# A change to a kernel

A Trainium2 kernel in Tile. Each change is traced through the code before it is run; then its result is given, and at the end why.

## The inputs

From the reference program:

~~~python
D_MODEL = 1024
BATCH = 1
SEQ = 256
DEPTH = 1
HEAD_DIM = 64
SB_HEADS = 8
DIL_GROUPS = ((128, 1), (512, 4), (2048, 16))
DIL_HEADS_PER_GROUP = 4
N_DIL_GROUPS = len(DIL_GROUPS)
DIL_HEADS = DIL_HEADS_PER_GROUP * N_DIL_GROUPS
SB_WIDTH = SB_HEADS * HEAD_DIM
DIL_WIDTH = DIL_HEADS * HEAD_DIM
DIL_OUT_WIDTH = DIL_HEADS_PER_GROUP * HEAD_DIM
IN_COLS = 3 * SB_WIDTH + 3 * DIL_WIDTH + 2 * D_MODEL
Q_BLOCK = 128
ROPE_THETA = 10000.0
PEER_HEADS = 8
PEER_NKEYS = 128
PEER_EXPERTS = PEER_NKEYS * PEER_NKEYS
PEER_QDIM = 256
PEER_HALF = PEER_QDIM // 2
PEER_TOPK = 16
PEER_TOKEN_CHUNK = 128
N_MOD = 6
EPS = 1e-6
PLE_DIM = 256
SGU_CHUNK = 128
SGU_GROUPS = 8
SGU_WIDTH = D_MODEL
SGU_GROUP_DIM = SGU_WIDTH // SGU_GROUPS
ATT_HEADS = 16
ATT_WIDTH = ATT_HEADS * HEAD_DIM
MOBA_BLOCK = 256
MOBA_TOPK = 3
Q_CHUNK = 64
REL_BUCKETS = 32
REL_MAX_DIST = 1024
D_FF = 4 * D_MODEL
SPLITS = (SGU_WIDTH, SGU_WIDTH, ATT_WIDTH, ATT_WIDTH, ATT_WIDTH, D_MODEL, D_MODEL)
def setup_inputs(seed=0):
    out = dict(first_inputs(seed))
    for name, value in second_inputs(seed + 1).items():
        if name != "x":
            out[name + "_2"] = value
    return out
def setup_inputs(seed=0):
    import zlib
    import numpy as np
    out = dict(_drawn_inputs(seed))
    spreads = {}
    factors = {'b_ada': 5.446,
     'g_mix': 8.0,
     'g_ffn': 6.124,
     'ln_v_g_2': 4.943,
     'ln_v_b_2': 8.0,
     'norm_ple_g_2': 26.278}
    for name, (base, spread) in spreads.items():
        noise = np.random.default_rng([zlib.crc32(name.encode()), seed]).standard_normal(out[name].shape)
        drawn = base * np.exp(spread * noise) if base else spread * noise
        out[name] = __import__('jax').numpy.asarray(drawn.astype(out[name].dtype))
    for name, factor in factors.items():
        out[name] = (out[name] * factor).astype(out[name].dtype)
    return out
~~~

## The kernel

This version passes the check below. Parts that the changes do not touch are left out, as marked.

~~~python
import math
from contextlib import ExitStack
import numpy as np
import concourse.bass as bass
import concourse.tile as tile
from concourse import mybir
from concourse._compat import with_exitstack
F32 = mybir.dt.float32
F32R = mybir.dt.float32r
F16 = mybir.dt.float16
U32 = mybir.dt.uint32
AF = mybir.ActivationFunctionType
OP = mybir.AluOpType
AX = mybir.AxisListType
PSUM = bass.MemoryType.PSUM
DRAM = bass.MemoryType.DRAM
P = 128
T = 256
D = 1024
KD = D // P
# ... lines 21 to 35 left out
TB = 16
WSCALE = 2.0 ** 14
class Stream:
    def __init__(self, nc, raw, hl, items):
        self.nc, self.raw, self.hl, self.items = nc, raw, hl, items
        self.tiles = {}
# ... lines 42 to 44 left out
        self.lo_pool = 0.0
# ... lines 46 to 50 left out
            t = self.raw.tile([P, 2048], F32, name="wraw")
# ... lines 52 to 59 left out
            hi = self.hl.tile([P, 2048], F32R, name="whi")
# ... lines 61 to 80 left out
    def ahead(self, n):
        while len(self.ready) < self.taken + n and self.nproc < len(self.items):
            self.process()
    def until(self, pred):
        while not pred():
            self.process()
@with_exitstack
def block_kernel(ctx: ExitStack, tc: tile.TileContext, A, out, tap=lambda *a: None):
    nc = tc.nc
    ctx.enter_context(tc.manual_schedule())
    const = ctx.enter_context(tc.tile_pool(name="const", bufs=1))
    raw = ctx.enter_context(tc.tile_pool(name="raw", bufs=RAW_BUFS))
    hlp = ctx.enter_context(tc.tile_pool(name="hl", bufs=HL_BUFS))
    psA = ctx.enter_context(tc.tile_pool(name="psA", bufs=2, space=PSUM))
    dram = ctx.enter_context(tc.tile_pool(name="dram", bufs=1, space=DRAM))
# ... lines 96 to 102 left out
    nc.sync.dma_start(vec, A["vec"])
    xT = const.tile([P, KD, T], F32, name="xT")
    nc.scalar.dma_start(xT, A["x"])
    cst = const.tile([P, NCONST], F32, name="cst")
    ones = const.tile([P, P], F32, name="ones")
    nc.vector.memset(ones, 1.0)
    ident = cst[:, C_ID:C_ID + P]
    def col(name, k=0, n=1):
        i = VEC[name] * KD + k
        return vec[:, i:i + n]
    modc = const.tile([P, 6 * KD], F32, name="modc")
    gfm = const.tile([P, KD], F32, name="gfm")
    nc.vector.tensor_mul(gfm, col("g_final", 0, KD), col("norm_mix", 0, KD))
    gsc = const.tile([P, 2 * KD], F32, name="gsc")
    scol = const.tile([P, KD], F32, name="scol")
    act_set(SET_EXP)
    nc.scalar.activation(scol, col("c", 0, KD), AF.Tanh, scale=0.5)
# ... lines 120 to 155 stand in the diff
            mains.append(("w", A[name][i], name))
    def add_at(name, i):
        mains.append(("w", A[name][i], name))
    add("w_in", 19)
    add("sbo", 2)
    for i in range(19, 23):
        add_at("w_in", i)
    add("dilo", 1)
    add("w_out", 4)
    add("pq", 8)
# ... lines 166 to 172 left out
    add("w_in2", 28)
    add("w_out2", 4)
    add_at("ff1", 0)
    for i in range(16):
        if i + 1 < 16:
            add_at("ff1", i + 1)
        add_at("ff2", i)
    add("ple", 1)
    add("gate", 4)
    items = ada[:8]
# ... lines 183 to 189 stand in the diff
    def rel_table(rp):
        if True:
            rb = rp.tile([32, 16], F32, name="rb")
            nc.gpsimd.dma_start(rb, A["rel"])
            oh = rp.tile([32, 2, 384], F32, name="ohr")
            nc.gpsimd.dma_start(oh, A["ohrel"])
            ps = psA.tile([P, 2, T], F32, name="mm")
            pv = ps.rearrange("p a b -> p (a b)")
            nc.tensor.matmul(pv[:16, 0:384], rb, oh[:, 0, :], start=True, stop=True)
            v = rp.tile([16, 384], F32, name="relv")
            nc.vector.tensor_add(v, pv[:16, 0:384], oh[:16, 1, :])
            relrow = dram.tile([16, 384], F32, name="relrow")
            nc.gpsimd.dma_start(relrow, v)
            nc.gpsimd.dma_start(spread, bass.AP(tensor=relrow.tensor, offset=relrow.offset,
                                                ap=[[384, 16], [0, P], [1, 384]]))
    def mm3(ps, pairs):
        n = len(pairs)
        for i, (lh, ll, rh, rl) in enumerate(pairs):
# ... lines 208 to 231 stand in the diff
        return ps
    def accumulate(acc, hi, lo, ah, al, first, last):
        hv, lv = (x.rearrange("p (i d) -> p i d", i=2) for x in (hi, lo))
        for d, i in ([(d, i) for d in range(8) for i in range(2)] if last else
                     [(d, i) for i in range(2) for d in range(8)]):
            ps = acc[d // 2][:, d % 2, :]
            c = slice(d * P, (d + 1) * P)
            nc.tensor.matmul(ps, hv[:, i, c], ah[:, i, :], start=first and i == 0 and d % 2 == 0, stop=False,
                             skip_group_check=True)
            nc.tensor.matmul(ps, hv[:, i, c], al[:, i, :], start=False, stop=False, skip_group_check=True)
            nc.tensor.matmul(ps, lv[:, i, c], ah[:, i, :], start=False, stop=last and i == 1, skip_group_check=True)
    def split(pool, src, shape, tag, bufs=None):
        kw = {} if bufs is None else {"bufs": bufs}
        hi = pool.tile(shape, F32R, name=tag + "h", **kw)
        lo = pool.tile(shape, F32R, name=tag + "l", **kw)
        nc.scalar.copy(hi, src)
        nc.vector.tensor_sub(lo, src, hi)
# ... lines 249 to 261 stand in the diff
    rA, rB = rv[:, 0, :], rv[:, 1, :]
    def rsqrt(pool, v, r):
        act_set(SET_LN)
        y = pool.tile([P, T], F32, name="ny")
        nc.scalar.activation(y, v, AF.Ln)
        nc.scalar.activation(y, y, AF.Exp, scale=-0.5)
        t = pool.tile([P, T], F32, name="nt")
        nc.vector.tensor_mul(t, y, y)
        nc.vector.tensor_mul(t, t, v)
        nc.vector.tensor_scalar(t, t, -0.5, 1.5, op0=OP.mult, op1=OP.add)
        nc.vector.tensor_mul(r, y, t)
    def rstd(pool, ps, r):
        v = pool.tile([P, T], F32, name="nv")
        nc.vector.tensor_scalar(v, ps, 1.0 / D, EPS, op0=OP.mult, op1=OP.add)
        rsqrt(pool, v, r)
    def new_h():
        return hpool.tile([P, KD, T], F32R, name="hh"), hpool.tile([P, KD, T], F32R, name="hlo")
    def scaled(h, k, src, g):
        nc.scalar.activation(h[0][:, k, :], src[:, k, :], AF.Identity, scale=g[:, k:k + 1])
        nc.vector.scalar_tensor_tensor(h[1][:, k, :], src[:, k, :], g[:, k:k + 1], h[0][:, k, :],
# ... lines 282 to 296 stand in the diff
                nc.vector.tensor_scalar(xn[:, k, :], xn[:, k, :], gsc[:, k:k + 1], modc[:, SH1 + k:SH1 + k + 1],
                                        op0=OP.mult, op1=OP.add)
                nc.scalar.copy(h[0][:, k, :], xn[:, k, :])
                nc.vector.tensor_sub(h[1][:, k, :], xn[:, k, :], h[0][:, k, :])
        b1 = es.enter_context(open_pool("b1", 1))
        ac = es.enter_context(open_pool("b1c", 2))
        nc.scalar.dma_start(cst, A["cst"])
        c1 = b1.tile([P, NCONST1], F32, name="c1")
        nc.scalar.dma_start(c1, A["cst1"])
        cos, sin = c1[:, K_COS:K_COS + T], c1[:, K_SIN:K_SIN + T]
        dmask = c1[:, K_DIL:].rearrange("p (t g k) -> p t g k", t=2, g=3)
        qs = b1.tile([P, 4, T], F32, name="qs")
        ks = b1.tile([P, 4, T], F32, name="ks")
        vs = b1.tile([P, 2, 512], F32, name="vs")
        vd = b1.tile([P, 2, 768], F32, name="vd")
        qd = b1.tile([P, 3, 2, T], F32, name="qd")
        kd = b1.tile([P, 3, 2, T], F32, name="kd")
        sgs = b1.tile([P, KD, T], F32, name="sgs")
        sgd = b1.tile([P, KD, T], F32, name="sgd")
        osb = [b1.tile([P, 4, T], F32R, name=n) for n in ("osh", "osl")]
        odl = [b1.tile([P, 2, T], F32R, name=n) for n in ("odh", "odl")]
        def rope(dst, ps):
            t = ac.tile([P, 4, T], F32, name="dsT")
# ... lines 320 to 325 left out
        pes = ExitStack()
        pz = pes.enter_context(tc.tile_pool(name="pz", bufs=2, space=PSUM))
        pf = pes.enter_context(tc.tile_pool(name="pf", bufs=1, space=PSUM))
# ... lines 329 to 333 left out
        def sb_z(i):
            r = slice(64 * (i % 2), 64 * (i % 2) + 64)
# ... lines 336 to 338 left out
            lL = ac.tile([P, 2, 384], F32, name="ds")
# ... lines 340 to 396 left out
        def dl_t(i, pd):
# ... lines 398 to 401 left out
            for g in range(3):
                for kt in range(t + 1):
                    nc.tensor.transpose(pt[:, j, :], s[:, g, kt * P:(kt + 1) * P], ident)
                    j += 1
            sT = ac.tile([P, 6, P], F32, name="dsT")
            nc.scalar.copy(sT[:, 0:j, :], pt[:, 0:j, :])
            dst[i] = sT
        def dl_o(i, pd):
            hh, t = divmod(i, 2)
            sT = dst.pop(i)
# ... lines 412 to 414 left out
            r = slice(64 * (hh % 2), 64 * (hh % 2) + 64)
            j, n = 0, 3 * (t + 1)
            for g in range(3):
                for kt in range(t + 1):
                    c = (4 * g + hh) * 64
                    nc.tensor.matmul(o[r, t * P:(t + 1) * P], vd[:, kt, c:c + 64], sT[:, j, :],
# ... lines 421 to 432 left out
        for u in range(2):
            ps = unit_T("w_in", h)
            nc.scalar.activation(qs[:, 2 * u:2 * u + 2, :], ps, AF.Copy, scale=0.125)
        for u in range(2):
            ps = unit_T("w_in", h)
            nc.scalar.copy(ks[:, 2 * u:2 * u + 2, :], ps)
        s = 0
        for u in range(2):
            ps = unit_tok("w_in", h)
            nc.scalar.copy(vs[:, :, u * T:(u + 1) * T], ps)
            sb_step(s)
            s += 1
        for dst_t in (qd, kd):
            for g in range(3):
                ps = unit_T("w_in", h)
# ... lines 448 to 461 stand in the diff
            def gates(dst_t):
                nonlocal s
                for u in range(4):
                    ps = unit_T("w_in", h)
                    nc.scalar.activation(dst_t[:, 2 * u:2 * u + 2, :], ps, AF.Tanh, scale=0.5)
                    dl_step(s, pd)
                    s += 1
            def gated(ps, j, gt, dst_t):
                nc.vector.scalar_tensor_tensor(dst_t[:, j:j + 2, :], gt[:, j:j + 2, :], 1.0, ps, op0=OP.add, op1=OP.mult)
            gates(sgs)
            for u in range(2):
                for x, ps in enumerate(unit_T("sbo", osb, kt=4, nt=4)):
# ... lines 474 to 479 stand in the diff
                s += 1
        mg = [hpool.tile([P, KD, T], F32R, name=n) for n in ("hh", "hlo")]
        hi, lo = ws.next("dilo")
        hv, lv = (x.rearrange("p (k n) -> p k n", k=2) for x in (hi, lo))
        for j in range(0, KD, 2):
            ps = psA.tile([P, 2, T], F32, name="mm")
            for jj in range(2):
                c = slice((j + jj) * P, (j + jj + 1) * P)
                mm3(ps[:, jj, :], [(hv[:, k, c], lv[:, k, c], odl[0][:, k, :], odl[1][:, k, :]) for k in range(2)])
            gated(ps, j, sgd, sgd)
            nc.vector.tensor_add(sgs[:, j:j + 2, :], sgs[:, j:j + 2, :], sgd[:, j:j + 2, :])
            nc.scalar.copy(mg[0][:, j:j + 2, :], sgs[:, j:j + 2, :])
            nc.vector.tensor_sub(mg[1][:, j:j + 2, :], sgs[:, j:j + 2, :], mg[0][:, j:j + 2, :])
        tap("merged", sgs)
        ws.until(adone)
        es.close()
        es = ExitStack()
# ... lines 497 to 502 stand in the diff
            for jj in range(2):
# ... lines 504 to 510 stand in the diff
    def peer():
        es = ExitStack()
        pp = es.enter_context(open_pool("pp", 1))
        p2 = es.enter_context(open_pool("p2", 2))
        rts = ExitStack()
        rt = rts.enter_context(open_pool("rt", 1, side="right"))
        sub = [rt.tile([P, 16, P], F32, name=f"sub{tt}") for tt in range(2)]
        with open_pool("s1", 1) as s1:
            keys = s1.tile([P, 16, P], F32, name="keys")
            nc.gpsimd.dma_start(keys.rearrange("p a b -> p (a b)"), A["keys"])
            qT = s1.tile([P, 16, T], F32, name="qT")
            h = new_h()
            for k in range(KD):
                y = s1.tile([P, T], F32, name="nyk", bufs=3)
                nc.vector.scalar_tensor_tensor(y, xT[:, k, :], gsc[:, KD + k:KD + k + 1], rA, op0=OP.mult, op1=OP.mult)
                sh = modc[:, SH2 + k:SH2 + k + 1]
                nc.scalar.activation(h[0][:, k, :], y, AF.Identity, bias=sh)
                nc.vector.scalar_tensor_tensor(h[1][:, k, :], y, sh, h[0][:, k, :], op0=OP.add, op1=OP.subtract)
            for u in range(8):
                ps = unit_T("pq", h)
                nc.scalar.copy(qT[:, 2 * u:2 * u + 2, :], ps)
            for tt in range(2):
                for b in range(4):
                    ps = psA.tile([P, 2, T], F32, name="mm")
                    pv = ps.rearrange("p a b -> p (a b)")
                    for j in range(4):
                        i = 4 * b + j
                        nc.tensor.matmul(pv[:, j * P:(j + 1) * P], qT[:, i, tt * P:(tt + 1) * P], keys[:, i, :],
                                         start=True, stop=True)
                    nc.scalar.copy(sub[tt][:, 4 * b:4 * b + 4, :], pv.rearrange("p (a b) -> p a b", b=P))
# ... lines 541 to 550 left out
        def top16(vals, idx, src, tmp):
            nc.vector.max(vals[:, 0:8], src)
            nc.vector.max_index(idx[:, 0:8], vals[:, 0:8], src)
# ... lines 554 to 567 left out
        def decode(tt):
            ab = rt.tile([P, 2, 128], U32, name="ab")
            pv = pos.rearrange("p a b -> p (a b)")
# ... lines 571 to 604 left out
        ras = ExitStack()
# ... lines 606 to 617 left out
        def do_u(n):
            ps = unit_T("u", h)
            (dst, _, _), = ring(2 * n, 2)
            nc.scalar.activation(dst, ps, AF.Gelu_apprx_tanh)
        def hots(g, b):
            oj = p2.tile([P, P, TB], F16, name="oj")
            c = slice(b * TB, (b + 1) * TB)
            nc.vector.tensor_tensor(oj, iota, jT[:, None, c].to_broadcast([P, P, TB]), op=OP.is_equal)
            gs = [P, GROUP, TB]
            oi = p2.tile(gs, F16, name="oi")
            nc.vector.tensor_tensor(oi, iota[:, g * GROUP:(g + 1) * GROUP, :], iT[:, None, c].to_broadcast(gs),
                                    op=OP.is_equal)
            o1 = p2.tile(gs, F16, name="o1")
# ... lines 631 to 633 left out
        gates = [(g, b) for g in range(4) for b in range(T // TB)]
        hot = {}
        def gate_step():
            g, b = gates.pop(0)
            oj, o1, oi = hot.pop((g, b)) if (g, b) in hot else hots(g, b)
            gp = pg.tile([P, 512], F32, name="g")
            for t in range(TB):
                gv = gp[:, t * GROUP:(t + 1) * GROUP]
                nc.tensor.matmul(gv, oj[:, :, t], o1[:, :, t], start=True, stop=False)
                nc.tensor.matmul(gv, oj[:, :, t], oi[:, :, t], start=False, stop=True)
            gi = gp.rearrange("p (t i) -> p i t", t=TB)
            for a, o, m in ring(g * GROUP, GROUP):
                a = a[:, :, b * TB:(b + 1) * TB]
                nc.vector.scalar_tensor_tensor(a, gi[:, o:o + m, :], 1.0 / WSCALE, a, op0=OP.mult, op1=OP.mult)
        def gate_ahead():
            if gates:
                hot[gates[0]] = hots(*gates[0])
        acc2 = [pv_.tile([P, 2, T], F32, name=f"va{j}") for j in range(4)]
        av = {}
        def v_ahead(n):
            (src, _, _), = ring(2 * n, 2)
            av[n] = split(p2, src, [P, 2, T], "av")
        def do_v(n):
            hi, lo = ws.next("v")
            ah, al = av.pop(n)
# ... lines 659 to 672 stand in the diff
                    decode(n // 8)
            if n in (10, 18):
# ... lines 675 to 681 stand in the diff
        assert len(gates) == 3 * nb
        v_ahead(0)
# ... lines 684 to 724 stand in the diff
        rows = bm.tile([P, 2 * D], F32, name="rows")
        nc.gpsimd.dma_start(rows, bass.AP(tensor=A["rows"].tensor, offset=A["rows"].offset, ap=[[0, P], [1, 2 * D]]))
        bsp = b2.tile([P, 8, P], F32, name="bsp")
        nc.gpsimd.dma_start(bsp.rearrange("p a b -> p (a b)"),
                            bass.AP(tensor=A["bsp"].tensor, offset=A["bsp"].offset, ap=[[0, P], [1, D]]))
        wsp = b2.tile([P, 8, P], F32, name="wsp")
        nc.gpsimd.dma_start(wsp, A["wsp"])
        bias = b2.tile([P, 16, T], F32, name="bias")
        nc.gpsimd.dma_start(bias, bass.AP(tensor=spread.tensor, offset=spread.offset + 127,
# ... lines 734 to 740 stand in the diff
        yb = b2.tile([P, KD, T], F32, name="yb")
# ... lines 742 to 748 stand in the diff
                    dg = ac.tile([P, P], F32, name="dg")
                    nc.vector.scalar_tensor_tensor(dg, rB[:, tt * P:(tt + 1) * P], 1.0, ident, op0=OP.mult,
                                                   op1=OP.mult, accum_out=scl[:, tt:tt + 1])
            for tt in range(2):
                nc.scalar.activation(vv[:, tt, u * T:(u + 1) * T], ps[:, tt, :], AF.Gelu_apprx_tanh,
                                     scale=scl[:, tt:tt + 1])
        for u in range(4):
            ps = unit_T("w_in2", h)
            v = slice(2 * u, 2 * u + 2)
            nc.vector.tensor_mul(ya[:, v, :], ps, rB2)
            nc.scalar.activation(ya[:, v, :], ya[:, v, :], AF.Gelu_apprx_tanh)
            for k in (2 * u, 2 * u + 1):
                nc.vector.scalar_tensor_tensor(xT[:, k, :], xT[:, k, :], col("g_final", k), rA, op0=OP.mult, op1=OP.mult)
        tap("xb", xT)
        def layer_norm(tt):
            x = vv[:, tt, :]
            stt = ac.tile([P, 2, 6], F32, name="bst")
            for i in range(2):
                nc.vector.bn_stats(stt[:, i, :], x[:, i * 512:(i + 1) * 512])
            mv = ac.tile([P, 8], F32, name="bmv")
            nc.vector.bn_aggr(mv[:, 0:2], stt)
            nc.vector.tensor_scalar(mv[:, 2:3], mv[:, 1:2], EPS, None, op0=OP.add)
            nc.scalar.activation(mv[:, 3:4], mv[:, 2:3], AF.Ln)
            nc.scalar.activation(mv[:, 3:4], mv[:, 3:4], AF.Exp, scale=-0.5)
            nc.vector.tensor_mul(mv[:, 4:5], mv[:, 3:4], mv[:, 3:4])
            nc.vector.tensor_mul(mv[:, 4:5], mv[:, 4:5], mv[:, 2:3])
            nc.vector.tensor_scalar(mv[:, 4:5], mv[:, 4:5], -0.5, 1.5, op0=OP.mult, op1=OP.add)
            nc.vector.tensor_mul(mv[:, 3:4], mv[:, 3:4], mv[:, 4:5])
            nc.vector.tensor_scalar(x, x, mv[:, 0:1], mv[:, 3:4], op0=OP.subtract, op1=OP.mult)
            nc.vector.tensor_mul(x, x, rows[:, 0:D])
            nc.vector.tensor_add(x, x, rows[:, D:2 * D])
        pes = ExitStack()
        pz = pes.enter_context(tc.tile_pool(name="pz2", bufs=2, space=PSUM))
        pf = pes.enter_context(tc.tile_pool(name="pf2", bufs=1, space=PSUM))
        def mix(g):
            ps = pf.tile([P, 2, P], F32, name="mx")
            for n in range(2):
                nc.tensor.matmul(ps[:, n, :], vv[:, n, g * P:(g + 1) * P], wsp[:, g, :], start=True, stop=True)
            t = ac.tile([P, 2, P], F32, name="mxs")
            nc.vector.tensor_add(t, ps, bsp[:, g, None, :].to_broadcast([P, 2, P]))
            yv = ya[:, g, :].rearrange("p (n t) -> p n t", n=2)
            nc.vector.tensor_mul(yv, yv, t)
        st = {}
        def at_z(i):
# ... lines 793 to 802 left out
            nc.vector.tensor_scalar(m[:, 2:4], m[:, 0:2], -1.0, None, op0=OP.mult)
# ... lines 804 to 806 left out
            nc.vector.tensor_scalar(s[:, 0:P], s[:, 0:P], m[:, 6:7], None, op0=OP.mult)
            nc.vector.tensor_scalar(s[:, P:384], s[:, P:384], m[:, 7:8], None, op0=OP.mult)
            st[i] = s
        def at_t(i):
# ... lines 811 to 814 left out
            sT = ac.tile([P, 384], F32, name="asT")
            nc.scalar.copy(sT, pt)
            st[i] = sT
        def at_o(i):
            sT = st.pop(i)
            r = slice(64 * (i % 2), 64 * (i % 2) + 64)
# ... lines 821 to 823 left out
            c = slice(64 * i, 64 * i + 64)
# ... lines 825 to 837 left out
        def fill():
            at_step(step[0])
            step[0] += 1
        for b in range(4):
            ps = unit_T("w_in2", h)
            nc.vector.scalar_tensor_tensor(qT[:, 2 * b:2 * b + 2, :], ps, 0.125, rB2, op0=OP.mult, op1=OP.mult)
# ... lines 844 to 865 stand in the diff
            nc.scalar.activation(t, t, AF.Tanh, scale=0.5)
            return t
        for u in range(4):
            t = gate(unit_T("w_in2", h), "gt")
            yv = ya[:, 2 * u:2 * u + 2, :]
            nc.vector.scalar_tensor_tensor(yv, t, 1.0, yv, op0=OP.add, op1=OP.mult)
            fill()
        tap("ya", ya)
        mg = [bm.tile([P, KD, T], F32R, name=n) for n in ("vv", "rows")]
# ... lines 875 to 882 stand in the diff
            nc.scalar.copy(mg[0][:, v, :], t)
            nc.vector.tensor_sub(mg[1][:, v, :], t, mg[0][:, v, :])
# ... lines 885 to 921 stand in the diff
                fl = ac.tile([P, 2, T], F32R, name="fl")
                nc.vector.tensor_mul(r, r, r)
                nc.scalar.copy(fh, r)
                nc.vector.tensor_sub(fl, r, fh)
                hid[n] = (fh, fl)
            def ff2(n):
                fh, fl = hid.pop(n)
# ... lines 929 to 940 stand in the diff
                nc.vector.tensor_mul(t, acc2[j // 2], rA2)
# ... lines 942 to 948 stand in the diff
        hv, lv = (x.rearrange("p (k n) -> p k n", k=2) for x in (hi, lo))
        for j in range(0, KD, 2):
            ps = psA.tile([P, 2, T], F32, name="mm")
            for jj in range(2):
# ... lines 953 to 958 stand in the diff
        pn2 = psN.tile([P, T], F32, name="ssq2")
        for u in range(4):
            ps = unit_T("gate", h)
            v = slice(2 * u, 2 * u + 2)
            t = ac.tile([P, 2, T], F32, name="gt3")
            nc.vector.tensor_mul(t, ps, rB2)
# ... lines 965 to 971 stand in the diff
        o = b3.tile([P, KD, T], F32, name="o")
        for k in range(KD):
            nc.vector.scalar_tensor_tensor(o[:, k, :], xT[:, k, :], g[:, k:k + 1], rA, op0=OP.mult, op1=OP.mult)
            if k % 2:
                nc.sync.dma_start(ov[:, k - 1:k + 1, :], o[:, k - 1:k + 1, :])
# ... lines 977 to 985 stand in the diff
def _wide(w, kt, n):
    r, c = w.shape
    a = w.reshape(r // (kt * P), kt, P, c // n, n).transpose(0, 3, 2, 1, 4)
    return np.ascontiguousarray(a).reshape(-1, P, kt * n)
def _vec8(v):
    return np.ascontiguousarray(np.asarray(v).reshape(-1, P).T)
def _consts():
    i = np.arange(P)
    c = np.zeros((P, NCONST), np.float32)
    c[:, C_ID:C_ID + P] = np.eye(P)
    c[:, C_NTRI:C_NTRI + P] = np.where(i[:, None] > i[None, :], -1.0, 0.0)
# ... lines 997 to 1000 left out
    c1 = np.zeros((P, NCONST1), np.float32)
    half = 32
    inv = np.float32(10000.0) ** (-np.arange(half, dtype=np.float32) / np.float32(half))
    ang = np.arange(T, dtype=np.float32)[:, None] * inv[None, :]
    c1[:, K_COS:K_COS + T] = np.tile(np.cos(ang).T, (4, 1))
    c1[:, K_SIN:K_SIN + T] = np.tile(np.sin(ang).T, (4, 1))
    m = np.full((P, 2, 3, T), NEG, np.float32)
    s = np.arange(T)
    for tt in range(2):
        t = tt * P + i
        for g, (w, r) in enumerate(((128, 1), (512, 4), (2048, 16))):
            d = t[:, None] - s[None, :]
            m[:, tt, g][(d >= 0) & (d <= w) & (d % r == 0)] = 0.0
    c1[:, K_DIL:] = m.reshape(P, -1)
    dist = 255 - np.arange(384)
    n = np.maximum(dist, 0)
    nf = np.maximum(n, 16).astype(np.float32)
    large = 16 + (np.log(nf / np.float32(16)) / np.float32(math.log(1024 / 16)) * np.float32(16)).astype(np.int32)
    b = np.where(n < 16, n, np.minimum(large, 31))
    oh = np.zeros((32, 2, 384), np.float32)
    oh[b, 0, np.arange(384)] = 1.0
    oh[:, 0, dist < 0] = 0.0
    oh[:, 1, dist < 0] = NEG
    return c, c1, oh
def _pack(i):
    f = {k: np.asarray(v) for k, v in i.items()}
    a = {}
    a["x"] = np.ascontiguousarray(f["x"][0].T.reshape(KD, P, T).transpose(1, 0, 2))
    a["p"] = np.ascontiguousarray(f["p_2"][0, 0].T.reshape(2, P, T).transpose(1, 0, 2))
# ... lines 1030 to 1036 stand in the diff
        return x.transpose(0, 1, 3, 2, 4).reshape(D, 768)
    a["w_in"] = _cols(np.concatenate([w[:, :1536], halves(1536), halves(2304), w[:, 3072:]], axis=1))
    a["sbo"] = _wide(f["w_sb_o"][0], 4, 512)
    a["dilo"] = _wide(f["w_dil_o"][0], 2, 1024)
    a["w_out"] = _cols(f["w_out"][0])
    a["pq"] = _cols(f["w_pq"][0])
    a["keys"] = np.ascontiguousarray(f["peer_keys"][0].reshape(16, P, P).transpose(2, 0, 1)).reshape(P, -1)
# ... lines 1044 to 1050 left out
    parts.append(w[:, 5120:])
    a["w_in2"] = _cols(np.concatenate(parts, axis=1))
    a["w_out2"] = _cols(f["w_out_2"][0])
    a["ff1"] = _cols(f["w_ff1_2"][0])
# ... lines 1055 to 1057 left out
    a["rel"] = np.ascontiguousarray(f["rel_bias_2"])
    a["rows"] = np.concatenate([f["ln_v_g_2"][0], f["ln_v_b_2"][0]])
    a["bsp"] = np.ascontiguousarray(f["b_sgu_spatial_2"][0].reshape(-1))
    a["wsp"] = np.ascontiguousarray(f["w_sgu_spatial_2"][0].transpose(2, 0, 1))
    a["cst"], a["cst1"], a["ohrel"] = _consts()
    return a
def kernel(**inputs):
# ... lines 1065 to 1075 left out
    return np.ascontiguousarray(y.transpose(1, 0, 2).reshape(D, T).T).reshape(1, T, D)
~~~

## The check

Each version is built for the chip and then run in the instruction-level simulator with its race detector on. The run must end, and the outputs must be finite and agree with the reference within bounds. A version can fail by a data race, a semaphore race, a deadlock, NaN or inf, wrong values, a read of memory that it has not written, or a refusal by the build. The simulator fills memory that was never written with NaN and refuses most reads of bytes that still belong to an earlier tile. Tile gives a tile its slot at its first write; tiles of one tag take their slots in the order in which the code first writes them, while other ready work may be reordered; a deadlock over slots is found when the kernel is built.

## Change 1, to the kernel above

~~~diff
--- before.py
+++ after.py
@@ -120,36 +120,38 @@
     nc.vector.scalar_tensor_tensor(scol, scol, 1.0, col("c", 0, KD), op0=OP.add, op1=OP.mult)
     nc.vector.tensor_scalar(scol, scol, 0.5, None, op0=OP.mult)
     SH1, SC1, GT1, SH2, SC2, GT2 = (i * KD for i in range(6))
-    ada_done = [0, 0, 0]
+    ada_done = [0] * 6
     hpool = ctx.enter_context(tc.tile_pool(name="hpool", bufs=1))
     adap = ExitStack()
     ap_pool = adap.enter_context(tc.tile_pool(name="adap", bufs=1))
-    acc = ap_pool.tile([P, 2048], F32, name="adacc")
-    def ada_step(part, k):
+    acc = ap_pool.tile([P, D], F32, name="adacc")
+    acc0 = [acc, ap_pool.tile([P, D], F32, name="adacc2")]
+    def ada_step(part, kk):
         def fn(t):
-            if k == 0:
-                nc.vector.tensor_scalar(acc, t, scol[:, 0:1], None, op0=OP.mult)
-            else:
-                nc.vector.scalar_tensor_tensor(acc, t, scol[:, k:k + 1], acc, op0=OP.mult, op1=OP.add)
+            acc = acc0[part % 2]
+            for k in (2 * kk, 2 * kk + 1):
+                w = t[:, (k % 2) * D:(k % 2 + 1) * D]
+                if k == 0:
+                    nc.vector.tensor_scalar(acc, w, scol[:, 0:1], None, op0=OP.mult)
+                else:
+                    nc.vector.scalar_tensor_tensor(acc, w, scol[:, k:k + 1], acc, op0=OP.mult, op1=OP.add)
             ada_done[part] += 1
-            if k == KD - 1:
+            if kk == 3:
                 ps = psA.tile([P, 2, T], F32, name="mm")
                 pv = ps.rearrange("p a b -> p (a b)")
-                for j in range(16):
+                for j in range(KD):
                     nc.tensor.matmul(pv[:, j:j + 1], acc[:, j * P:(j + 1) * P], ones[:, 0:1],
                                      start=True, stop=True)
-                c0 = part * 16
-                nc.vector.tensor_add(modc[:, c0:c0 + 16], pv[:, 0:16], col("b_ada", c0, 16))
-                if part == 0:
-                    nc.vector.tensor_scalar(gsc[:, 0:KD], modc[:, SC1:SC1 + KD], 1.0, None, op0=OP.add)
+                m = modc[:, part * KD:(part + 1) * KD]
+                nc.vector.tensor_add(m, pv[:, 0:KD], col("b_ada", part * KD, KD))
                 if part == 1:
-                    nc.vector.tensor_scalar(modc[:, GT1:GT1 + KD], modc[:, GT1:GT1 + KD], 0.5, None, op0=OP.mult)
+                    nc.vector.tensor_scalar(gsc[:, 0:KD], m, 1.0, None, op0=OP.add)
                 if part == 2:
-                    nc.vector.scalar_tensor_tensor(gsc[:, KD:], modc[:, SC2:SC2 + KD], 1.0, col("g_ffn", 0, KD),
-                                                   op0=OP.add, op1=OP.mult)
+                    nc.vector.tensor_scalar(m, m, 0.5, None, op0=OP.mult)
+                if part == 4:
+                    nc.vector.scalar_tensor_tensor(gsc[:, KD:], m, 1.0, col("g_ffn", 0, KD), op0=OP.add, op1=OP.mult)
         return fn
-    ada = [("ada", A["w_ada"][k * P:(k + 1) * P, p * 2048:(p + 1) * 2048], ada_step(p, k))
-           for p in range(3) for k in range(KD)]
+    ada = [("ada", A["w_ada"][4 * p + kk], ada_step(p, kk)) for p in range(6) for kk in range(4)]
     mains = []
     def add(name, n):
         for i in range(n):
@@ -183,7 +185,7 @@
     rest = ada[8:]
     for i, m in enumerate(mains):
         items.append(m)
-        if rest and i >= 1:
+        if rest and i % 2 == 0:
             items.append(rest.pop(0))
     ws = Stream(nc, raw, hlp, items)
     spread = dram.tile([16, P, 384], F32, name="spread")
@@ -208,24 +210,39 @@
             nc.tensor.matmul(ps, lh, rh, start=i == 0, stop=False)
             nc.tensor.matmul(ps, lh, rl, start=False, stop=False)
             nc.tensor.matmul(ps, ll, rh, start=False, stop=i == n - 1)
-    def unit_T(name, h, kt=KD, nt=2):
+    def mm3k(ps, pairs_of):
+        for k in range(KD):
+            for j in range(2):
+                (lh, ll, rh, rl) = pairs_of(j, k)
+                nc.tensor.matmul(ps[:, j, :], lh, rh, start=k == 0 and j == 0, stop=False, skip_group_check=True)
+                nc.tensor.matmul(ps[:, j, :], lh, rl, start=False, stop=False, skip_group_check=True)
+                nc.tensor.matmul(ps[:, j, :], ll, rh, start=False, stop=k == KD - 1, skip_group_check=True)
+    def unit_T(name, h, kt=KD, nt=2, by_k=False):
         hi, lo = ws.next(name)
         hv = hi.rearrange("p (k n) -> p k n", k=kt)
         lv = lo.rearrange("p (k n) -> p k n", k=kt)
         res = []
         for j in range(0, nt, 2):
             ps = psA.tile([P, 2, T], F32, name="mm")
+            if by_k:
+                mm3k(ps, lambda jj, k: (hv[:, k, jj * P:(jj + 1) * P], lv[:, k, jj * P:(jj + 1) * P],
+                                        h[0][:, k, :], h[1][:, k, :]))
+                return ps
             for jj in range(2):
                 c = (j + jj) * P
                 mm3(ps[:, jj, :], [(hv[:, k, c:c + P], lv[:, k, c:c + P], h[0][:, k, :], h[1][:, k, :])
                                    for k in range(kt)])
             res.append(ps)
         return res if len(res) > 1 else res[0]
-    def unit_tok(name, h):
+    def unit_tok(name, h, by_k=False):
         hi, lo = ws.next(name)
         hv = hi.rearrange("p (k n) -> p k n", k=KD)
         lv = lo.rearrange("p (k n) -> p k n", k=KD)
         ps = psA.tile([P, 2, T], F32, name="mm")
+        if by_k:
+            mm3k(ps, lambda tt, k: (h[0][:, k, tt * P:(tt + 1) * P], h[1][:, k, tt * P:(tt + 1) * P],
+                                    hv[:, k, :], lv[:, k, :]))
+            return ps
         for tt in range(2):
             s = slice(tt * P, (tt + 1) * P)
             mm3(ps[:, tt, :], [(h[0][:, k, s], h[1][:, k, s], hv[:, k, :], lv[:, k, :]) for k in range(KD)])
@@ -249,13 +266,20 @@
         return hi, lo
     def open_pool(name, bufs, **kw):
         return tc.tile_pool(name=name, bufs=bufs, reuse_waits="tile", **kw)
-    def ssq(pool, ps, src, first, last, scale=None):
-        sq = pool.tile([P, 2, T], F32, name="sq", bufs=2)
+    def squares(pool, src, scale=None):
+        sq = pool.tile([P, 2, T], F32, name="sq")
         if scale is None:
             nc.scalar.activation(sq, src, AF.Square)
         else:
             for j in range(2):
                 nc.scalar.activation(sq[:, j, :], src[:, j, :], AF.Square, scale=scale[:, j:j + 1])
+        return sq
+    def ssum2(ps, a, b, first, last):
+        for j in range(2):
+            nc.tensor.matmul(ps[:, 0, :], ones, a[:, j, :], start=first and j == 0, stop=last and j == 1,
+                             skip_group_check=True)
+            nc.tensor.matmul(ps[:, 1, :], ones, b[:, j, :], start=False, stop=last and j == 1, skip_group_check=True)
+    def ssum(ps, sq, first, last):
         for j in range(2):
             nc.tensor.matmul(ps, ones, sq[:, j, :], start=first and j == 0, stop=last and j == 1)
     rv = const.tile([P, 2, T], F32, name="rv")
@@ -282,15 +306,16 @@
                                        op0=OP.mult, op1=OP.subtract)
     def block1():
         es = ExitStack()
-        with open_pool("np", 1) as np_, open_pool("psN", 1, space=PSUM) as psN:
+        with open_pool("np", 1) as np_, open_pool("psN", 1, space=PSUM) as psN, \
+                open_pool("npq", 2) as nq:
             ps = psN.tile([P, T], F32, name="ssq")
             for j in range(0, KD, 2):
-                ssq(np_, ps, xT[:, j:j + 2, :], j == 0, j == KD - 2)
+                ssum(ps, squares(nq, xT[:, j:j + 2, :]), j == 0, j == KD - 2)
             rstd(np_, ps, rA)
             xn = np_.tile([P, KD, T], F32, name="xn")
             for k in range(KD):
                 nc.vector.scalar_tensor_tensor(xn[:, k, :], xT[:, k, :], col("g_mix", k), rA, op0=OP.mult, op1=OP.mult)
-            ws.until(lambda: ada_done[0] == KD)
+            ws.until(lambda: ada_done[1] == 4)
             ws.ahead(1)
             h = new_h()
             for k in range(KD):
@@ -448,14 +473,13 @@
                 rope(dst_t[:, g], ps)
                 sb_step(s)
                 s += 1
-        rel_table(b1)
         for u in range(3):
             ps = unit_tok("w_in", h)
             nc.scalar.copy(vd[:, :, u * T:(u + 1) * T], ps)
             sb_step(s)
             s += 1
         pes.close()
-        adone = lambda: all(n == KD for n in ada_done)
+        adone = lambda: all(n == 4 for n in ada_done)
         act_set(SET_EXP)
         with tc.tile_pool(name="pd", bufs=1, space=PSUM) as pd:
             s = 0
@@ -474,6 +498,7 @@
                     gated(ps, 4 * u + 2 * x, sgs, sgs)
                 dl_step(s, pd)
                 s += 1
+            rel_table(b1)
             gates(sgd)
             while s < 10:
                 dl_step(s, pd)
@@ -497,6 +522,7 @@
         ac = es.enter_context(open_pool("np", 2))
         psN = es.enter_context(open_pool("psN", 1, space=PSUM))
         pn = psN.tile([P, T], F32, name="ssq")
+        sqs = []
         for u in range(4):
             ps = unit_T("w_out", mg)
             v = slice(2 * u, 2 * u + 2)
@@ -504,7 +530,10 @@
                 j = 2 * u + jj
                 nc.vector.scalar_tensor_tensor(xT[:, j, :], ps[:, jj, :], modc[:, GT1 + j:GT1 + j + 1], xT[:, j, :],
                                                op0=OP.mult, op1=OP.add)
-            ssq(ac, pn, xT[:, v, :], u == 0, u == 3)
+            sqs.append(squares(ac, xT[:, v, :]))
+            if u:
+                ssum(pn, sqs.pop(0), u == 1, False)
+        ssum(pn, sqs.pop(0), False, True)
         rstd(ac, pn, rA)
         tap("x1", xT)
         es.close()
@@ -659,14 +688,16 @@
             accumulate(acc2, hi, lo, ah, al, n == 0, n == nu - 1)
         nb = T // TB
         gu = GROUP // 2
-        ws.lo_pool = 0.75
+        ws.lo_pool = 1.0
         for n in range(2 * gu):
-            if n >= 19:
-                while len(gates) > 4 * nb - min(nb, -(-(n - 18) * nb // (2 * gu - 20))):
-                    gate_step()
-                    if n < 2 * gu - 1:
-                        gate_ahead()
+            due = 4 * nb - min(nb, -(-(n - 18) * nb // (2 * gu - 20))) if n >= 19 else 4 * nb
+            if len(gates) > due:
+                gate_step()
+                gate_ahead()
             do_u(n)
+            if len(gates) > due:
+                gate_step()
+                gate_ahead()
             if n < 16:
                 topk(n // 8, n % 8)
                 if n % 8 == 7:
@@ -675,7 +706,7 @@
                 turn(n // 16)
             if n == 18:
                 rts.close()
-                rb = es.enter_context(open_pool("rb", 1, side="right"))
+                rb = ras.enter_context(open_pool("rb", 1, side="right"))
                 rings.append(rb.tile([P, RING_B, T], F32, name="ringB"))
                 ws.lo_pool = 0.2
                 gate_ahead()
@@ -684,41 +715,59 @@
         ws.lo_pool = 0.0
         for n in range(nu):
             g, i = divmod(n, gu)
-            while len(gates) > max(0, (3 - g) * nb - min(nb, -(-(i + 1) * nb // (gu - 1)))):
+            due = max(0, (3 - g) * nb - min(nb, i + 1 + (i >= 8)))
+            if len(gates) > due:
                 gate_step()
             if n + 1 < nu:
                 v_ahead(n + 1)
             do_v(n)
             gate_ahead()
+            if len(gates) > due:
+                gate_step()
+                gate_ahead()
             if n + 2 * gu < nu:
                 do_u(n + 2 * gu)
         pgs.close()
         ras.close()
         h = new_h()
-        with open_pool("psN", 1, space=PSUM) as psN, open_pool("np", 2) as p2:
-            p1 = psN.tile([P, T], F32, name="ssq")
-            pb = psN.tile([P, T], F32, name="ssqb")
-            for j in range(KD):
-                nc.vector.scalar_tensor_tensor(xT[:, j, :], acc2[j // 2][:, j % 2, :], modc[:, GT2 + j:GT2 + j + 1],
-                                               xT[:, j, :], op0=OP.mult, op1=OP.add)
-                scaled(h, j, xT, gfm)
-                if j % 2:
-                    v = slice(j - 1, j + 1)
-                    ssq(p2, p1, xT[:, v, :], j == 1, j == KD - 1)
-                    ssq(p2, pb, xT[:, v, :], j == 1, j == KD - 1, col("g_final", j - 1, 2))
-            tap("x2", xT)
-            rstd(p2, p1, rA)
-            v = p2.tile([P, T], F32, name="nv")
+        end = ExitStack()
+        psN = end.enter_context(open_pool("psN", 1, space=PSUM, side="right"))
+        np_ = end.enter_context(open_pool("npe", 1, side="right"))
+        nq = end.enter_context(open_pool("npq", 4, side="right"))
+        pn = psN.tile([P, 2, T], F32, name="ssq")
+        sqs = []
+        for j in range(KD):
+            nc.vector.scalar_tensor_tensor(xT[:, j, :], acc2[j // 2][:, j % 2, :], modc[:, GT2 + j:GT2 + j + 1],
+                                           xT[:, j, :], op0=OP.mult, op1=OP.add)
+            scaled(h, j, xT, gfm)
+            if j % 2:
+                v = slice(j - 1, j + 1)
+                sqs.append((squares(nq, xT[:, v, :]), squares(nq, xT[:, v, :], col("g_final", j - 1, 2))))
+            if j in (3, 5):
+                a, b = sqs.pop(0)
+                ssum2(pn, a, b, j == 3, False)
+        tap("x2", xT)
+        es.close()
+        def factors():
+            while sqs:
+                a, b = sqs.pop(0)
+                ssum2(pn, a, b, False, not sqs)
+            rstd(np_, pn[:, 0, :], rA)
+            v = np_.tile([P, T], F32, name="nv")
             nc.vector.tensor_mul(v, rA, rA)
-            nc.vector.tensor_mul(v, v, pb)
+            nc.vector.tensor_mul(v, v, pn[:, 1, :])
             nc.vector.tensor_scalar(v, v, 1.0 / D, EPS, op0=OP.mult, op1=OP.add)
-            rsqrt(p2, v, rB)
+            rsqrt(np_, v, rB)
             nc.vector.tensor_mul(rB, rB, rA)
-        es.close()
-        return h
-    def block2(h):
+            end.close()
+        return h, factors
+    def block2(h, factors):
         es = ExitStack()
         bm = es.enter_context(open_pool("bm", 1))
+        vv = bm.tile([P, 2, D], F32, name="vv")
+        ps0 = unit_tok("w_in2", h, by_k=True)
+        factors()
+        ps1 = unit_tok("w_in2", h)
         e2 = ExitStack()
         b2 = e2.enter_context(open_pool("b2", 1))
         ac = e2.enter_context(open_pool("b2c", 2))
@@ -734,7 +783,6 @@
                                           ap=[[383, P], [P * 384, 16], [1, T]]))
         nc.gpsimd.tensor_mul(wsp, wsp, cst[:, None, C_TRIL:C_TRIL + P].to_broadcast([P, 8, P]))
         ya = b2.tile([P, KD, T], F32, name="ya")
-        vv = bm.tile([P, 2, D], F32, name="vv")
         qT = b2.tile([P, KD, T], F32, name="qT")
         kT = b2.tile([P, KD, T], F32, name="kT")
         va = b2.tile([P, 2, D], F32, name="va")
@@ -742,7 +790,7 @@
         scl = b2.tile([P, 2], F32, name="scl")
         rB2 = rB[:, None, :].to_broadcast([P, 2, T])
         for u in range(4):
-            ps = unit_tok("w_in2", h)
+            ps = (ps0, ps1)[u] if u < 2 else unit_tok("w_in2", h)
             if u == 0:
                 act_set(SET_GELU)
                 for tt in range(2):
@@ -844,22 +892,25 @@
             if b == 0:
                 act_set(SET_LN)
                 layer_norm(0)
+            else:
+                fill()
+            if b > 1:
+                mix(4 * b - 8)
+                mix(4 * b - 7)
+            ps = unit_T("w_in2", h)
+            nc.vector.tensor_mul(kT[:, 2 * b:2 * b + 2, :], ps, rB2)
+            if b == 0:
                 layer_norm(1)
                 act_set(SET_EXP)
             else:
                 fill()
             if b > 1:
-                for g in range(4 * b - 8, 4 * b - 4):
-                    mix(g)
-            ps = unit_T("w_in2", h)
-            nc.vector.tensor_mul(kT[:, 2 * b:2 * b + 2, :], ps, rB2)
-            if b:
-                fill()
+                mix(4 * b - 6)
+                mix(4 * b - 5)
             ps = unit_tok("w_in2", h)
             for tt in range(2):
                 nc.scalar.activation(va[:, tt, b * T:(b + 1) * T], ps[:, tt, :], AF.Identity, scale=scl[:, tt:tt + 1])
-            if b:
-                fill()
+            fill()
         def gate(ps, name):
             t = ac.tile([P, 2, T], F32, name=name)
             nc.vector.tensor_mul(t, ps, rB2)
@@ -875,8 +926,6 @@
         for u in range(4):
             t = gate(unit_T("w_in2", h), "gt")
             fill()
-            if u == 3:
-                fill()
             v = slice(2 * u, 2 * u + 2)
             nc.vector.scalar_tensor_tensor(t, t, 1.0, yb[:, v, :], op0=OP.add, op1=OP.mult)
             nc.vector.tensor_add(t, t, ya[:, v, :])
@@ -885,37 +934,35 @@
         assert step[0] == 18
         tap("yb", yb)
         e2.close()
-        ac = es.enter_context(open_pool("np", 2))
+        pes.close()
+        tail(mg)
+        es.close()
+    def tail(mg):
+        es = ExitStack()
+        b3 = es.enter_context(open_pool("b3", 1))
+        ac = es.enter_context(open_pool("b3c", 3))
+        psN = es.enter_context(open_pool("psN", 1, space=PSUM))
+        pf_in = b3.tile([P, 2, T], F32, name="pin")
+        nc.gpsimd.dma_start(pf_in, A["p"])
+        ph = split(b3, pf_in, [P, 2, T], "ph")
+        pn = psN.tile([P, T], F32, name="ssq")
         h = new_h()
-        psN = pes.enter_context(open_pool("psN", 1, space=PSUM))
-        pn = psN.tile([P, T], F32, name="ssq")
+        sqs = []
         for u in range(4):
             ps = unit_T("w_out2", mg)
             v = slice(2 * u, 2 * u + 2)
             nc.vector.scalar_tensor_tensor(xT[:, v, :], ps, 0.5, xT[:, v, :], op0=OP.mult, op1=OP.add)
             for k in (2 * u, 2 * u + 1):
                 scaled(h, k, xT, col("norm_ffn", 0, KD))
-            ssq(ac, pn, xT[:, v, :], u == 0, u == 3)
-        rstd(ac, pn, rA)
-        nc.vector.tensor_mul(rA, rA, rA)
+            sqs.append(squares(ac, xT[:, v, :]))
+            if u:
+                ssum(pn, sqs.pop(0), u == 1, False)
         tap("x3", xT)
-        pes.close()
-        es.close()
-        return h
-    def tail(h):
-        es = ExitStack()
-        b3 = es.enter_context(open_pool("b3", 1))
-        ac = es.enter_context(open_pool("b3c", 3))
-        pf_in = b3.tile([P, 2, T], F32, name="pin")
-        nc.gpsimd.dma_start(pf_in, A["p"])
-        ph = split(b3, pf_in, [P, 2, T], "ph")
-        psN = es.enter_context(open_pool("psN", 1, space=PSUM))
-        pn = psN.tile([P, T], F32, name="ssq")
         with tc.tile_pool(name="pff", bufs=1, space=PSUM) as pff:
             acc2 = [pff.tile([P, 2, T], F32, name=f"fa{j}") for j in range(4)]
             hid = {}
             def ff1(n):
-                ps = unit_T("ff1", h)
+                ps = unit_T("ff1", h, by_k=n == 0)
                 r = ac.tile([P, 2, T], F32, name="fr")
                 nc.scalar.activation(r, ps, AF.Relu)
                 fh = ac.tile([P, 2, T], F32R, name="fh")
@@ -929,12 +976,16 @@
                 hi, lo = ws.next("ff2")
                 accumulate(acc2, hi, lo, fh, fl, n == 0, n == 15)
             ff1(0)
+            ssum(pn, sqs.pop(0), False, True)
+            rstd(ac, pn, rA)
+            nc.vector.tensor_mul(rA, rA, rA)
             for n in range(16):
                 if n + 1 < 16:
                     ff1(n + 1)
                 ff2(n)
             h = new_h()
             rA2 = rA[:, None, :].to_broadcast([P, 2, T])
+            pn = psN.tile([P, T], F32, name="ssq")
             for j in range(0, KD, 2):
                 v = slice(j, j + 2)
                 t = ac.tile([P, 2, T], F32, name="fr")
@@ -942,7 +993,9 @@
                 nc.vector.tensor_add(xT[:, v, :], xT[:, v, :], t)
                 for k in (j, j + 1):
                     scaled(h, k, xT, col("norm_ple", 0, KD))
-                ssq(ac, pn, xT[:, v, :], j == 0, j == KD - 2)
+                sqs.append(squares(ac, xT[:, v, :]))
+                if len(sqs) > 2:
+                    ssum(pn, sqs.pop(0), j == 4, False)
         tap("x4", xT)
         pj = b3.tile([P, KD, T], F32, name="pj")
         hi, lo = ws.next("ple")
@@ -953,6 +1006,9 @@
                 c = slice((j + jj) * P, (j + jj + 1) * P)
                 mm3(ps[:, jj, :], [(hv[:, k, c], lv[:, k, c], ph[0][:, k, :], ph[1][:, k, :]) for k in range(2)])
             nc.scalar.activation(pj[:, j:j + 2, :], ps, AF.Copy, scale=0.5)
+        while sqs:
+            ssum(pn, sqs[0], False, len(sqs) == 1)
+            sqs.pop(0)
         rstd(ac, pn, rB)
         rB2 = rB[:, None, :].to_broadcast([P, 2, T])
         act_set(SET_EXP)
@@ -965,7 +1021,10 @@
             nc.scalar.activation(t, t, AF.Tanh, scale=0.5)
             nc.vector.scalar_tensor_tensor(t, t, 1.0, pj[:, v, :], op0=OP.add, op1=OP.mult)
             nc.vector.tensor_add(xT[:, v, :], xT[:, v, :], t)
-            ssq(ac, pn2, xT[:, v, :], u == 0, u == 3)
+            sqs.append(squares(ac, xT[:, v, :]))
+            if u:
+                ssum(pn2, sqs.pop(0), u == 1, False)
+        ssum(pn2, sqs.pop(0), False, True)
         rstd(ac, pn2, rA)
         g = col("norm_final", 0, KD)
         ov = out
@@ -977,9 +1036,7 @@
         es.close()
     block1()
     adap.close()
-    h = peer()
-    h = block2(h)
-    tail(h)
+    block2(*peer())
 def _cols(w):
     k, n = w.shape
     return np.ascontiguousarray(w.reshape(k // P, P, n // 256, 256).transpose(2, 1, 0, 3)).reshape(n // 256, P, -1)
@@ -1030,7 +1087,8 @@
     vs = [f["c"][0], f["g_mix"][0], f["g_ffn"][0], f["g_final"], f["norm_mix_g_2"][0], f["norm_ffn_g_2"][0],
           f["norm_ple_g_2"][0], f["norm_final_g_2"], f["b_ada"][0]]
     a["vec"] = np.concatenate([_vec8(v) for v in vs], axis=1)
-    a["w_ada"] = np.ascontiguousarray(f["w_ada"][0])
+    w = f["w_ada"][0].reshape(4, 2, P, 6, D).transpose(3, 0, 2, 1, 4)
+    a["w_ada"] = np.ascontiguousarray(w).reshape(24, P, 2 * D)
     w = f["w_in"][0]
     def halves(c0):
         x = w[:, c0:c0 + 768].reshape(D, 3, 4, 2, 32)
~~~

### Trace

1. Hunks in order.
- Ada: 6 parts × 4 items of 1 MB; `adacc` and `adacc2`, each `[P, D]`; `modc`/`gsc` writes; `psA` tag `mm`.
- Item list: an ada item follows each even-indexed main, not each main from index 1.
- `mm3k`, `by_k`: one PSUM bank, k-outer.
- `squares`/`ssum2`/`ssum` replace `ssq`; tag `sq` takes the pool's bufs.
- block1: pool `npq`, `until` on part 1, `rel_table` moved, `adone` counts 4, squares delayed by one.
- peer: gate pacing, `rb` moved to `ras`, right-side `end` pools, a returned `factors`.
- block2: `ps0`, `factors()`, `ps1` early; fills and mixes regrouped; `tail(mg)` called inside.
- tail: w_out2 included, second `ssq` tile, delayed sums.
- Host: `w_ada` relaid.

2. Ada arithmetic. `reshape(4, 2, P, 6, D).transpose(3, 0, 2, 1, 4)` puts input row (2kk+j)·128+p of part `part` at item 4·part+kk, columns j·1024 on. `w = t[:, (k % 2) * D:...]` with `k in (2 * kk, 2 * kk + 1)` matches. Part 0 writes modc columns 0..7 (SH1) and part 1 writes 8..15 (SC1), so `gsc` gets SC1+1. Part 2 is GT1 and part 4 is SC2. The bias is `col("b_ada", part * KD, KD)`. Correct.

3. Does the first wait hold? `items = ada[:8]` covers parts 0 and 1. `ada_done[1] == 4` is reached at the eighth item, and SH1 and SC1 are then both available. Closed.

4. The new spread. `rest = ada[8:]` has 16 entries, and `if rest and i % 2 == 0` attaches them after mains 0, 2, 4, ..., 30. Mains indices: w_in 0..18, sbo 19..20, w_in 21..24, dilo 25, w_out 26..29, pq starting at 30. So ada item 23, the last of part 5, lies behind main 30, which is the first pq unit. Before the change the last one lay behind main 16.

5. What does `ws.until(adone)` then require? It runs after `ws.next("dilo")`, when mains 0..25 are taken. `adone` demands `all(n == 4 for n in ada_done)`, including part 5. `until` only calls `process()` until the predicate holds, so it must pass main 30. Mains 26, 27, 28, 29 and 30 are therefore all processed while none has been consumed: the first `unit_T("w_out", mg)` comes after the until and after `es.close()`. Each main holds a `whi` slot and a lo counterpart until its matmuls read it. Five live pairs are needed.

6. Can the pool have five? HL_BUFS is in the left-out lines, so a bound is formed from printed tiles alone. Per partition in block1, in KiB:
- const: xT 8, ones 0.5, rv 2, cst at least 1.5 (three 128-column blocks named) = 12.
- hpool: hh and hlo, 16.
- b1: qs 4, ks 4, vs 4, vd 6, qd 6, kd 6, sgs 8, sgd 8, osb 8, odl 4, c1 8 = 66.
- b1c with two bufs: dsT 4 and ds 3, doubled = 14.
- adap: 8.
- rel_table in b1: ohr 3, relv 1.5 = 4.5, ignoring `rb`.

The sum is 120.5 KiB. The Trainium skill's SBUF page gives about 208 KiB usable per partition, which leaves 87.5 KiB (89,600 bytes). Five pairs are 5 × 16,384 = 81,920 bytes, and one raw buffer is 8,192, for 90,112 bytes in total. That already exceeds the remainder by 512 bytes, before the left-out tiles of b1c and const and with no load-ahead in raw. So HL_BUFS is at most 4, if the lo half is a `[P, 2048]` 4-byte tile like the hi half. `accumulate` and `unit_T` use hi and lo with the same layout, so that size is required of both. If lo instead sat in a raw slot, the five pairs alone would still need 80 KiB, leaving under one raw slot of spare space.

7. With at most four pairs, is it only a stall? Main 30's `whi` write waits for main 26's release, which is the end of the first w_out matmuls. In program order under `manual_schedule`, those matmuls follow part 5's matmul, `nc.tensor.matmul(pv[:, j:j + 1], acc[...], ones[:, 0:1], ...)`. That one needs VectorE's accumulation of ada item 23, issued after main 30 was processed. TensorE's matmuls keep program order, as the Trainium skill's TensorE page states. The w_out matmuls thus wait on part 5, part 5 on processing behind main 30, and main 30 on the w_out matmuls. The slot wait closes on itself.

8. Could an earlier consumer release the slot? dilo's pair (main 25) is read before the until and does free one. The five counted begin at 26, so dilo is not among them. Could part 5 be finished earlier by lookahead? Lookahead only moves mains 26..30 earlier, where more pairs are live. No escape appears in the printed lines.

9. `mm3k`: only k = 0, j = 0 starts. The bank's bits are cleared once, and j = 1's first matmul finds clear bits in its own columns and overwrites, which is the one-`first_mm` idiom of the Trainium skill's PSUM page. `ssum2` follows the same rule. Closed.

10. Peer squares. Pairs 0 and 1 fill the four slots of `npq`; pair 0 is summed at j = 3 before pair 2 is written at j = 5, and pair 1 at j = 5 before pair 3 at j = 7. `factors` sums pairs 2 and 3, the last with `not sqs` true. PSUM there is mm 2, acc2 4, ssq 1. Closed.

11. `ps0`, `ps1` take both `mm` slots. `factors()` uses only `pn`, and the third `unit_tok` comes at u = 2, after u = 0 read `ps0`. No lock there.

12. Gates. In the first loop, the 16 steps due by n = 30 advance at most two per trip, so `assert len(gates) == 3 * nb` holds. In the second, `i + 1 + (i >= 8)` reaches 16 at i = 14, before the next group's `do_v`. Closed.

13. Fills: b = 0 gives 1, b = 1..3 give 3 each, and the gate loops 4 + 4, for 18 in all; `assert step[0] == 18` holds. Mix groups at b = 2 are 0..3 and at b = 3 are 4..7, after `layer_norm(1)` at b = 0.

14. Tail. `b3c` has 3 `sq` slots. At j = 6 the fourth tile reuses the one summed at j = 4, and `while sqs` ends with stop on the last. The second `ssq` tile follows `rstd` of the first. PSUM is 2 + 2 + 4 = 8 banks. `mg` lies in `bm`, still open. Closed.

15. Weighing. Values, PSUM flags and counts all close. The fault met first is the item order of step 4: `until(adone)` needs five unconsumed weight pairs, and the printed tiles leave no room for that many. The hidden HL_BUFS, and the 512-byte margin against an approximate limit, are the remaining doubt. The forecast is a slot deadlock found at build.

Verdict before the run: it deadlocks (chance of passing: 22 in 100).

### Result

The version deadlocked.

~~~text
DeadlockException: Deadlock detected!
Tile whi_2290 (needed by I-2292, InstTensorCopy from kernel.py::62) is waiting for a slot of tag 'whi' (without tag= or offset=, a tile's tag is its name) of pool 'hl' (bufs=3); all of that tag's slots are held by whi_2135, whi_2206, whi_2280.
Tile wraw_2294 (needed by I-2295, InstDMACopy from kernel.py::52) is waiting for a slot of tag 'wraw' (without tag= or offset=, a tile's tag is its name) of pool 'raw' (bufs=4); all of that tag's slots are held by wraw_2204, wraw_2210, wraw_2284, wraw_2288.
If the tiles on a line above must be live at the same time, raise bufs= for their tag or give some of them another tag.
  line 1130, in kernel: with tile.TileContext(nc) as tc:
~~~

## Trying a fix

Steps 4 to 7 found this fault. The message gives the size that step 6 only bounded: `hl` has bufs=3, so `whi_2290` cannot join the three held `whi` tiles, and `wraw_2294` then waits behind four occupied `raw` slots. Part 5 must finish by main 28.

~~~diff
--- before.py
+++ after.py
@@ -186,5 +186,5 @@
     for i, m in enumerate(mains):
         items.append(m)
-        if rest and i % 2 == 0:
+        if rest and i % 3 != 2:
             items.append(rest.pop(0))
     ws = Stream(nc, raw, hlp, items)
~~~

Sixteen ada items now follow mains 0, 1, 3, 4 and so on to 22. All six parts finish no later than main 25 is processed, so `until(adone)` needs no unconsumed main and adds no `whi` claim. The items stay spread and no tile is added. Ada work shifts earlier in block1, beside the same `mm` slots. The main risk is a second fault in the peer, `factors` or tail rewrites that the deadlock hid. Chance of passing: 77 in 100.

The patched version passed the check.

The pass confirms the item order as the fault and that the forecast second fault did not appear in the check; the patched version was not run on a chip. The patch cures the fault. It gives up the even spacing behind every second main: the last ada item follows main 22, not 30, though the spread is still wider than the original's, which ended at main 16. The other hunks were only run together.

## Why change 1 failed

The deciding rule is that `ws.until(adone)` takes items strictly in stream order, so every main ahead of the last ada item must get its `whi` slot before the first `unit_T("w_out", mg)` can free one. It comes from the item list and the loop of `until`, with the pool's slot count in the message. The body of `process()` is left out; that it takes the items in list order is inferred from `self.nproc < len(self.items)`, and the message and the passing patch agree with it. Before the change, `i >= 1` protected these lines: the last ada item stood behind main 16, before `dilo` at main 25, so the wait needed no unread main.

On a chip. The build stops while the instructions are being ordered, so no program exists and nothing reaches a chip.

The trace in hindsight. The forecast was right, and by the real cause. Step 5 decided it, on the indices of step 4; both recount correctly, as does the sum of step 6.

Step 6 could only bound HL_BUFS at 4, because the constant is left out, and left open where the lo half lives; the message gives 3. Step 7's "Main 30's `whi` write waits for main 26's release" holds for four slots. With 3, the first to wait is likely main 29, and the cycle is the same.

The result settles the slot doubt of step 15. The patched version keeps the accumulation, pacing, `fill` and tail changes of steps 9 to 14, so its pass supports closing them in the simulator.

To carry over. When work is re-interleaved in an in-order item stream, count the unconsumed weight tiles that each wait-until must pass before their first reader, and compare that count with the pool's bufs.
